# A change to a kernel

A Trainium2 kernel in Tile. Each change is traced through the code before it is run; then its result is given, and at the end why.

## The inputs

From the reference program:

~~~python
D_MODEL = 1024
BATCH = 1
SEQ = 1024
DEPTH = 1
N_META = 16
S5_WIDTH = D_MODEL // 2
S5_GROUP = 16
S5_GROUPS = S5_WIDTH // S5_GROUP
S5_STATE = 64
DT_MIN = 1e-3
DT_MAX = 1e-1
M_HEADS = 4
M_DK = D_MODEL // 8
M_DV = D_MODEL // 4
M_QK_WIDTH = M_HEADS * M_DK
M_V_WIDTH = M_HEADS * M_DV
M_CHUNK = 64
CONV_WIDTH = 4
D_FF = 4 * D_MODEL
ALPHA = (2.0 * DEPTH) ** 0.25
BETA = (8.0 * DEPTH) ** -0.25
LN_EPS = 1e-5
IN_SIZES = (S5_WIDTH, M_QK_WIDTH, M_QK_WIDTH, M_V_WIDTH, M_V_WIDTH, M_HEADS, M_HEADS, D_MODEL, D_MODEL)
IN_WIDTH = sum(IN_SIZES)
F_GATE_OFFSET = S5_WIDTH + 2 * M_QK_WIDTH + 2 * M_V_WIDTH + M_HEADS
kernel_name = "hybrid_s5_mlstm_gated_block"
~~~

The reference program's inputs, by name, type and shape:

~~~text
x: float32 [1, 1024, 1024]
meta_tokens: float32 [16, 1024]
ln0_g: float32 [1024]
ln0_b: float32 [1024]
w_in: float32 [1, 1024, 5640]
b_in: float32 [1, 5640]
qk_conv_w: float32 [1, 4, 1024]
qk_conv_b: float32 [1, 1024]
s5_lambda_re: float32 [1, 32, 64]
s5_lambda_im: float32 [1, 32, 64]
s5_log_dt: float32 [1, 32]
s5_b_re: float32 [1, 32, 64, 16]
s5_b_im: float32 [1, 32, 64, 16]
s5_c_re: float32 [1, 32, 16, 64]
s5_c_im: float32 [1, 32, 16, 64]
s5_d: float32 [1, 512]
s5_w_glu: float32 [1, 512, 2048]
m_norm_g: float32 [1, 1024]
m_w_out: float32 [1, 1024, 1024]
w_o: float32 [1, 1024, 1024]
ln1_g: float32 [1, 1024]
ln1_b: float32 [1, 1024]
w_up: float32 [1, 1024, 4096]
b_up: float32 [1, 4096]
w_down: float32 [1, 4096, 1024]
ln2_g: float32 [1, 1024]
ln2_b: float32 [1, 1024]
~~~

## The kernel

This version passes the check below. Parts that the changes do not touch are left out, as marked.

~~~python
import math
from contextlib import ExitStack
import numpy as np
import concourse.bass as bass
import concourse.tile as tile
from concourse import mybir
from concourse._compat import with_exitstack
F32 = mybir.dt.float32
F32R = mybir.dt.float32r
I32 = mybir.dt.int32
AF = mybir.ActivationFunctionType
OP = mybir.AluOpType
P = 128
D = 1024
KT = D // P
SEQ = 1024
META = 16
LEN = SEQ + META
HEADS = 4
DK = 128
DV = 256
NCH = 9
NB = LEN // 8
FF = 4096
ALPHA = 2.0 ** 0.25
EPS = 1e-5
SLOT = 1056
NEG = -1.0e30
FAR = 30000.0
JU, JQ, JK, JO, JGS, JGM = 0, 4, 8, 12, 20, 28
# ... lines 31 to 35 left out
MAGIC = 1.5 * 2 ** 23
ORDER = "q0 q1 v0 q2 v1 o0 o1 q3 v2 o2 o3 u0 u1 u2 u3 v3 o4 o5 o6 o7 g0 g1 g2 g3 g4 g5 g6 g7 m0"
S5_START = "u0"
BLK = ((0, 256), (256, 640), (640, 1040))
HALF = ((0, 512), (512, 1024))
def rows0(t):
    return t * P, P if t < 8 else META
def chunk(c):
    return (0, META) if c == 0 else (META + (c - 1) * P, P)
class Lane:
    def __init__(self):
        self.q = []
        self.at = 0.0
    def add(self, gen):
        self.q.append(gen)
    def run(self, now):
        while self.q and self.at <= now:
            try:
                d = next(self.q[0])
                self.at = (self.at if now == float("inf") else max(self.at, now)) + d
            except StopIteration:
                self.q.pop(0)
    def step(self):
        while self.q:
            try:
                next(self.q[0])
                return
            except StopIteration:
                self.q.pop(0)
    def drain(self):
        self.run(float("inf"))
        self.at = 0.0
# ... lines 68 to 72 left out
):
    nc = tc.nc
    v_, a_, g_, t_ = nc.vector, nc.scalar, nc.gpsimd, nc.tensor
    const = ctx.enter_context(tc.tile_pool(name="const", bufs=1, side="left"))
    big = ctx.enter_context(tc.tile_pool(name="big", bufs=30, side="left"))
    psum = ctx.enter_context(tc.tile_pool(name="psum", bufs=1, space=bass.MemoryType.PSUM))
    dram = ctx.enter_context(tc.tile_pool(name="dram", bufs=1, space=bass.MemoryType.DRAM))
    mid_ctx = ExitStack()
    mid = mid_ctx.enter_context(tc.tile_pool(name="mid", bufs=1, side="left"))
    h8_ctx = ExitStack()
    h8 = h8_ctx.enter_context(tc.tile_pool(name="h8", bufs=1, side="right"))
    def slot(name, dt=F32):
        return big.tile([P, SLOT], dt, tag="s", name=name)
    def mmps(name="mm"):
        return psum.tile([P, 512], F32, tag="mm", bufs=5, name=name)
    def sdps(name="sd"):
        return psum.tile([P, 512], F32, tag="sd", bufs=3, name=name)
    def f32(ap):
        return ap.bitcast(F32)
    def row_bcast(src, n, off=0):
        return bass.AP(tensor=src.tensor, offset=src.offset + off, ap=[[0, P], [1, n]])
    lanes = {"ml": Lane(), "cv": Lane(), "s5": Lane(), "s5c": Lane(), "s5g": Lane()}
    clock = [0.0]
    def pump(dt):
        clock[0] += dt
        for l in lanes.values():
            l.run(clock[0])
    jp = const.tile([P, P], I32, name="jp")
    g_.iota(jp, pattern=[[1, P]], base=0, channel_multiplier=-1)
    ident = const.tile([P, P], F32, name="ident")
    v_.tensor_scalar(ident, jp, 0.0, None, op0=OP.is_equal)
    mask = const.tile([P, P], F32, name="mask")
    v_.tensor_scalar(mask, jp, 0.0, FAR, op0=OP.is_lt, op1=OP.mult)
    eps_t = const.tile([P, 1], F32, name="eps_t")
    v_.memset(eps_t, EPS)
    hpi_t = const.tile([P, 1], F32, name="hpi_t")
    v_.memset(hpi_t, math.pi / 2)
    ln0t = const.tile([P, 2, KT], F32, name="ln0t")
    bft = const.tile([P, 36], F32, name="bft")
    ln1t = const.tile([P, 2, KT], F32, name="ln1t")
    bupt = const.tile([P, 32], F32, name="bupt")
    convt = const.tile([P, 8, 5], F32, name="convt")
    mngt = const.tile([P, 8], F32, name="mngt")
    def rsqrt(var, n, pre, pool):
        y = pool.tile([P, 16], F32, tag="rs_y", bufs=4, name=pre + "y")[:, :n]
        u = pool.tile([P, 16], F32, tag="rs_u", bufs=4, name=pre + "u")[:, :n]
        a_.activation(y, var, AF.Sqrt, bias=eps_t[:, 0:1])
        v_.reciprocal(y, y)
        v_.scalar_tensor_tensor(u, var, EPS, y, op0=OP.add, op1=OP.mult)
        v_.tensor_tensor(u, u, y, op=OP.mult)
        v_.tensor_scalar(u, u, -0.5, 1.5, op0=OP.mult, op1=OP.add)
        v_.tensor_tensor(y, y, u, op=OP.mult)
        return y
    def row_stats(src, pre, pool):
        st = pool.tile([P, 2, 6], F32, tag="ln_st", bufs=3, name=pre + "st")
        mv = pool.tile([P, 2], F32, tag="ln_mv", bufs=4, name=pre + "mv")
        for i in range(2):
            v_.bn_stats(st[:, i, :], src[:, i * 512:(i + 1) * 512])
        v_.bn_aggr(mv, st.rearrange("p a b -> p (a b)"))
        return mv, rsqrt(mv[:, 1:2], 1, pre, pool)
    class Job:
        def __init__(self, loads, run):
            self.loads, self.run = loads, run
            self.raw, self.w, self.tag, self.ran = None, None, None, set()
    ring = [None]
    def load_w(job):
        job.raw = []
        for src, n in job.loads:
            r = slot("wraw") if ring[0] is None else ring[0].tile([P, 1024], F32, tag="wr", bufs=3, name="wraw")
            nc.sync.dma_start(r[:, :n], src)
            job.raw.append(r)
# ... lines 144 to 157 left out
    def mm3(ps, terms, every=2):
        n = len(terms)
        dt = 3 * every * max(0.108, ps.shape[-1] / 2400.0)
        for i, (ah, al, bh, bl) in enumerate(terms):
            t_.matmul(ps, ah, bh, start=(i == 0), stop=False)
            t_.matmul(ps, ah, bl, start=False, stop=False)
            t_.matmul(ps, al, bh, start=False, stop=(i == n - 1))
            if i % every == every - 1:
                pump(dt)
    def next_split(jobs, i):
        if i + 1 < len(jobs) and jobs[i + 1].w is None:
            split_w(jobs[i + 1])
    hT_hi = h8.tile([P, KT, LEN], F32R, name="hT_hi")
    hT_lo = h8.tile([P, KT, LEN], F32R, name="hT_lo")
    ah_dr = dram.tile([SEQ, D], F32, name="ah_dr")
    all_jobs = []
    def fm_run(blocks, base, evac, done=None):
        def one(job, bi):
            (wh, wl), = job.w
            c0, c1 = blocks[bi]
            ps = mmps()
            mm3(ps[:, :c1 - c0],
                [(wh[:, k * P:(k + 1) * P], wl[:, k * P:(k + 1) * P],
                  hT_hi[:, k, base + c0:base + c1], hT_lo[:, k, base + c0:base + c1]) for k in range(KT)])
            evac(bi, c0, c1, ps[:, :c1 - c0])
        def run(job):
            for bi in range(len(blocks)):
                if bi in job.ran:
                    continue
                one(job, bi)
                if bi == 0:
                    job.after()
            if done:
                done()
        return run, one
    def fm_job(idx, blocks, base, evac, done=None):
        run, one = fm_run(blocks, base, evac, done)
        all_jobs.append(Job([(wf[idx].rearrange("p k f -> p (k f)"), KT * P)], run))
        all_jobs[-1].one = one
    IF = mid.tile([P, 2, NCH, HEADS], F32, name="IF")
    bift = const.tile([P, 8], F32, name="bift")
    acol = mid.tile([P, 36], F32, name="acol")
    ecol = mid.tile([P, 36], F32, name="ecol")
    grow_dr = dram.tile([36, P], F32, name="grow_dr")
    wrow_dr = dram.tile([36, P], F32, name="wrow_dr")
    QK, VT, HM, HMREADY = {}, {}, {}, set()
    def qk_job(h, isk):
        st = {}
        ci = h + 4 * isk
        def evac(bi, c0, c1, ps):
            if bi == 0:
                st["pre"] = slot("cpre")
                v_.memset(st["pre"][:, 0:3], 0.0)
            a_.activation(st["pre"][:, 3 + c0:3 + c1], ps, AF.Identity, bias=bft[:, JQ + ci:JQ + ci + 1])
        def done():
            lanes["cv"].add(conv_steps(st["pre"]))
        def conv_steps(pre):
# ... lines 215 to 222 left out
            yield 1.2
            r = slot("kT" if isk else "qT")
            v_.scalar_tensor_tensor(r[:, :LEN], y[:, :LEN], DK ** -0.5 if isk else 1.0, pre[:, :LEN],
                                    op0=OP.mult, op1=OP.mult)
            QK[h, isk] = r
            yield 0.5
        fm_job(JQ + ci, BLK, 0, evac, done)
    def v_job(h):
        W = 264 if h == 0 else 256
        if h == 0:
            loads = [(wv0[:, 4 * i:4 * i + 4].rearrange("p k f -> p (k f)"), 4 * W) for i in range(2)]
        else:
            loads = [(wv[h - 1, :, 4 * i:4 * i + 4].rearrange("p k f -> p (k f)"), 4 * W) for i in range(2)]
        def run(job):
            bvt = mid.tile([P, DV], F32, tag="bvt", bufs=1, name="bvt")
# ... lines 238 to 241 left out
            v0 = mid.tile([P, 258], F32, tag="v0", bufs=2, name="v0")
# ... lines 243 to 265 left out
    def gates():
        with ExitStack() as gc:
            pool = [slot("gts"), slot("gts")]
            cnt = [0]
            def gt(name, n=P, rows=36):
                i = cnt[0]
                cnt[0] += 1
                return pool[i // 8][:rows, (i % 8) * P:(i % 8) * P + n]
# ... lines 274 to 295 left out
            row = mid.tile([1, 112], F32, name="row")
            mrow = mid.tile([1, 40], F32, name="mrow")
# ... lines 298 to 323 left out
    def bcast_row(dst, src, h):
        nc.sync.dma_start(dst[:, 0:META], bass.AP(tensor=src.tensor, offset=src.offset + h * P,
                                                  ap=[[0, P], [1, META]]))
        nc.sync.dma_start(dst[:, META:LEN].rearrange("p (c s) -> p c s", s=P),
                          bass.AP(tensor=src.tensor, offset=src.offset + (4 + h) * P,
                                  ap=[[0, P], [4 * P, NCH - 1], [1, P]]))
    def mlstm(h):
# ... lines 331 to 338 left out
        dec = mid.tile([P, 16], F32, tag="dec", bufs=2, name="dec")
# ... lines 340 to 350 left out
        def A(c):
            c0, n = chunk(c)
            if c < NCH - 1:
                ps = sdps("pk")
                t_.transpose(ps[:n, :DK], kT[:, c0:c0 + n], ident)
                kws[c] = mid.tile([P, DK], F32, tag="kw", bufs=2, name="kw")
                a_.activation(kws[c][:n], ps[:n, :DK], AF.Copy, scale=gB[:n, c0 + n - 1:c0 + n])
            if c > 0:
                ps = sdps("pS")
                t_.matmul(ps[:, :P], kT[:, c0:c0 + n], qT[:, c0:c0 + n], start=True, stop=True)
                sws[c] = mid.tile([P, P], F32, tag="sw", bufs=2, name="sw")
                v_.tensor_tensor(sws[c], ps[:, :P], gB[:, c0:c0 + n], op=OP.mult)
        nrm = {}
        def B(c):
# ... lines 365 to 369 left out
            if c < NCH - 1:
                pu = sdps("pu")
                t_.matmul(pu[:, :257], kws[c][:n], vt[c][:n, :257], start=True, stop=True)
                Cs[c + 1] = mid.tile([P, 258], F32, tag="C", bufs=2, name="C")
                if c == 0:
                    v_.tensor_copy(Cs[1][:, :257], pu[:, :257])
                else:
                    v_.scalar_tensor_tensor(Cs[c + 1][:, :257], Cs[c][:, :257], dec[:, c:c + 1], pu[:, :257],
                                            op0=OP.mult, op1=OP.add)
            if c > 0:
                i = (c - 1) % 4
                if i == 0:
                    nrm[(c - 1) // 4] = (slot("hraw"), mid.tile([P, 4, 2], F32, tag="hmv", bufs=2, name="hmv"))
                hraw, mv = nrm[(c - 1) // 4]
                hr = hraw[:, i * DV:(i + 1) * DV]
                dd = mid.tile([P, 2], F32, tag="dd", bufs=3, name="dd")
                st = mid.tile([P, 6], F32, tag="hst", bufs=3, name="hst")
# ... lines 387 to 423 left out
    us_dr = dram.tile([512, 8, NB], F32, name="us_dr")
    ys_dr = dram.tile([4, P, 8, P], F32, name="ys_dr")
    def u_job(i):
        st = {}
        def evac(bi, c0, c1, ps):
            if bi == 0:
                st["u"] = slot("uT")
            o = st["u"][:, :LEN].rearrange("p (j c) -> p c j", j=8)
            a_.activation(o[:, c0 // 8:c1 // 8, :], ps.rearrange("p (c j) -> p c j", j=8), AF.Identity,
                          bias=bft[:, JU + i:JU + i + 1])
        def done():
            nc.sync.dma_start(us_dr[i * P:(i + 1) * P].rearrange("p j c -> p (j c)"), st["u"][:, :LEN])
            UD.add(i)
            lanes["s5c"].add(s5_consts(i))
            lanes["s5"].add(s5_batch(i))
# ... lines 439 to 456 left out
    def cmul(eng, orr, oi, ar, ai, br, bi, t1, t2):
        eng.tensor_tensor(t1, ar, br, op=OP.mult)
        eng.tensor_tensor(t2, ai, bi, op=OP.mult)
        eng.tensor_tensor(orr, t1, t2, op=OP.subtract)
        eng.tensor_tensor(t1, ar, bi, op=OP.mult)
        eng.tensor_tensor(t2, ai, br, op=OP.mult)
        eng.tensor_tensor(oi, t1, t2, op=OP.add)
    def s5_pre():
        def t16(name):
            return mid.tile([P, 16], F32, name="s5_" + name)
        lam = mid.tile([P, 3, 16], F32, name="s5_lam")
# ... lines 468 to 472 left out
        dtl = mid.tile([32, 16], F32, name="s5_d")
        nc.sync.dma_start(dtl, s5d)
        S5["d"] = dtl
        eye = mid.tile([32, 16], F32, name="s5_eye")
        S5["eye"] = eye
        v_.tensor_tensor(eye, ident[:32, 0:16], ident[:32, 16:32], op=OP.add)
        S5["ni"] = mid.tile([P, 16], I32, name="s5_ni")
# ... lines 480 to 503 left out
        E = es[:, 0:288].rearrange("p (r e q) -> p r e q", r=2, q=16)
        ER = es[:, 288:544].rearrange("p (r e q) -> p r e q", r=2, q=16)
# ... lines 506 to 511 left out
        p8 = mid.tile([P, 2, 16], F32, name="s5_p8")
# ... lines 513 to 546 left out
        def v3(ap):
            return ap.rearrange("p (a b) -> p a b", b=16)
# ... lines 549 to 554 left out
    GEL = {}
    def s5_consts(b):
        E, ER = S5["E"], S5["ER"]
        q0 = 4 * b
        def B4(ri):
            return S5["bb"][:, ri * 256 + q0 * 16:ri * 256 + (q0 + 4) * 16].rearrange("p (q h) -> p q h", h=16)
        def C4(ri):
            return S5["bc"][:, 512 + ri * 256 + q0 * 16:512 + ri * 256 + (q0 + 4) * 16].rearrange(
                "p (q h) -> p q h", h=16)
        def E4(x, ri):
            return x[:, ri, :, q0:q0 + 4].rearrange("p e q -> p q e")
        Pt, tm = slot("s5P"), slot("s5tm")
        sh = [P, 4, 8, 16]
        def v4(ap):
            return ap.rearrange("p (q e h) -> p q e h", q=4, h=16)
# ... lines 570 to 598 left out
        BD = [Rr[:, 576:704].rearrange("p (q g h) -> p q g h", q=4, h=16),
# ... lines 600 to 631 left out
        T = slot("s5T")
# ... lines 633 to 650 left out
    def u_load(b):
        U = slot("s5U")
        uv = U[:, :8 * NB].rearrange("p (g c) -> p g c", g=8)
        for j in range(8):
            src = us_dr[b * P:(b + 1) * P, j, :].rearrange("(g h) c -> h g c", h=16)
            nc.sync.dma_start(uv[16 * j:16 * j + 16], src)
        S5["u", b] = U
        return U
    def s5_batch(b):
        U = S5["u", b] if ("u", b) in S5 else u_load(b)
# ... lines 661 to 666 left out
        Z = slot("s5Z")
# ... lines 668 to 693 left out
        def mid4(ap):
            return ap.rearrange("p (q c) -> p q c", q=4)[:, :, 1:129]
# ... lines 696 to 710 left out
        Y = slot("s5Y")
# ... lines 712 to 744 left out
    HMO = {}
    hm_dr = dram.tile([KT, P, D], F32, name="hm_dr")
    def o_job(f):
        def evac(bi, c0, c1, ps):
            if bi == 0:
                o_job.s = slot("osig")
            a_.activation(o_job.s[:, c0:c1], ps, AF.Sigmoid, bias=bft[:, JO + f:JO + f + 1])
            v_.tensor_tensor(HM[f][:, c0:c1], HM[f][:, c0:c1], o_job.s[:, c0:c1], op=OP.mult)
        def done():
            nc.sync.dma_start(hm_dr[f], HM.pop(f)[:, :D])
        fm_job(JO + f, HALF, META, evac, done)
    def hmo_load():
        rs = {}
        for k in range(KT + 2):
            if k < KT:
                rs[k] = slot("hmr")
                nc.sync.dma_start(rs[k][:, :D], hm_dr[k])
            if k >= 2:
                HMO[k - 2] = split_act(rs.pop(k - 2), "hmo")
            yield 0.6
    def split_act(src, name, n=1024):
        hi, lo = slot(name + "h", F32R), slot(name + "l", F32R)
        a_.activation(hi[:, :n], src[:, :n], AF.Copy)
        v_.tensor_tensor(lo[:, :n], src[:, :n], f32(hi[:, :n]), op=OP.subtract)
        return hi, lo
    MIX, SG, SGM = {}, {}, {}
    def gs_job(f):
        def evac(bi, c0, c1, ps):
            if bi == 0:
                SG[f] = slot("sgs")
            a_.activation(SG[f][:, c0:c1], ps, AF.Sigmoid, bias=bft[:, JGS + f:JGS + f + 1])
        fm_job(JGS + f, HALF, META, evac)
    def glu_job(f):
        def run(job):
# ... lines 779 to 785 left out
            for zz in (1, 0):
                for bi, (c0, c1) in enumerate(HALF):
# ... lines 788 to 793 left out
                    if zz:
                        a_.activation(z2[:, c0:c1], ps, AF.Sigmoid)
                        if bi == 0:
                            job.after()
                    else:
                        v_.tensor_tensor(z2[:, c0:c1], ps, z2[:, c0:c1], op=OP.mult)
                        v_.tensor_tensor(MIX[f][:, c0:c1], z2[:, c0:c1], MIX[f][:, c0:c1], op=OP.mult)
        all_jobs.append(Job([(wglu[f].rearrange("p k z f -> p (k z f)"), 1024)], run))
    def gm_job(f):
        def evac(bi, c0, c1, ps):
            if bi == 0:
                SGM[f] = slot("sgm")
            a_.activation(SGM[f][:, c0:c1], ps, AF.Sigmoid, bias=bft[:, JGM + f:JGM + f + 1])
        fm_job(JGM + f, HALF, META, evac)
# ... lines 808 to 825 left out
    def ln0_load(t):
        c0, n = rows0(t)
        xt = slot("x0")
        if t == 0:
            nc.sync.dma_start(xt[:META, :D], meta)
            nc.sync.dma_start(xt[META:, :D], x[0:P - META, :])
        else:
            nc.sync.dma_start(xt[:n, :D], x[c0 - META:c0 - META + n, :])
        return xt
    def mm_one(job, bi):
        job.one(job, bi)
        job.ran.add(bi)
    def ln0_pipe(xs, jobs):
        L, lo_todo, blocks = {}, [], []
        ready = {1: 0, 4: 1, 8: 2}
        for it in range(NCH + 2):
            A, B, C = it, it - 1, it - 2
# ... lines 843 to 855 left out
                def ev(k):
                    v_.tensor_scalar(h3[:, k, :n], pss[k // 4][:, (k % 4) * P:(k % 4) * P + n],
                                     ln0t[:, 0, k:k + 1], ln0t[:, 1, k:k + 1], op0=OP.mult, op1=OP.add)
                vq = [lambda k=k: ev(k) for k in (2, 3, 7)]
            if B >= 0 and B < NCH:
                nB = rows0(B)[1]
                mv, y, u = L.pop(B)
                v_.reciprocal(y, y)
            if A < NCH:
                nA = rows0(A)[1]
                xa = xs[A]
                st = mid.tile([P, 2, 6], F32, tag="ln_st", bufs=3, name="st0")
                v_.bn_stats(st[:nA, 0, :], xa[:nA, 0:512])
            if B >= 0 and B < NCH:
                v_.scalar_tensor_tensor(u, mv[:nB, 1:2], EPS, y, op0=OP.add, op1=OP.mult)
            if A < NCH:
                v_.bn_stats(st[:nA, 1, :], xa[:nA, 512:1024])
            if B >= 0 and B < NCH:
                v_.tensor_tensor(u, u, y, op=OP.mult)
            if A < NCH:
                mvA = mid.tile([P, 2], F32, tag="ln_mv", bufs=4, name="mv0")
                v_.bn_aggr(mvA[:nA], st[:nA].rearrange("p a b -> p (a b)"))
                yA = mid.tile([P, 16], F32, tag="rs_y", bufs=4, name="y0")[:nA, :1]
                uA = mid.tile([P, 16], F32, tag="rs_u", bufs=4, name="u0")[:nA, :1]
                a_.activation(yA, mvA[:nA, 1:2], AF.Sqrt, bias=eps_t[:nA, 0:1])
                L[A] = (mvA, yA, uA)
            if vq:
                vq.pop(0)()
            if B >= 0 and B < NCH:
                v_.tensor_scalar(u, u, -0.5, 1.5, op0=OP.mult, op1=OP.add)
            if vq:
                vq.pop(0)()
            if B >= 0 and B < NCH:
                v_.tensor_tensor(y, y, u, op=OP.mult)
            if vq:
                vq.pop(0)()
            if B >= 0 and B < NCH:
                v_.tensor_scalar(xs[B][:nB, :D], xs[B][:nB, :D], mv[:nB, 0:1], y, op0=OP.subtract, op1=OP.mult)
            if C >= 0:
                a_.activation(hT_hi[:, :, c0:c0 + n], h3[:, :, :n], AF.Copy)
                g_.tensor_tensor(hT_lo[:, :, c0:c0 + n], h3[:, :, :n], f32(hT_hi[:, :, c0:c0 + n]), op=OP.subtract)
            if lo_todo:
                lo_todo.pop(0)()
            if it < len(jobs):
                lo_todo.append(split_w(jobs[it], True))
            if blocks:
                mm_one(*blocks.pop(0))
            if C in ready and ready[C] < 2:
                blocks += [(j, ready[C]) for j in jobs]
        for bb in blocks:
            mm_one(*bb)
    def ln0_ah(t, xt):
        c0, n = rows0(t)
        r = META if t == 0 else 0
        g_.tensor_tensor(xt[:n, :D], xt[:n, :D], gB0[:n, :D], op=OP.mult)
        g_.tensor_tensor(xt[:n, :D], xt[:n, :D], bB0[:n, :D], op=OP.add)
        nc.sync.dma_start(ah_dr[c0 - META + r:c0 - META + n, :], xt[r:n, :D])
    for w in ORDER.split():
        n, i = w[0], int(w[1:])
        if n == "q":
            qk_job(i, 0)
            qk_job(i, 1)
        elif n == "v":
            v_job(i)
        elif n == "u":
            u_job(i)
        elif n == "o":
            o_job(i)
        elif n == "g":
            gs_job(i)
        else:
            gm_job(i)
        all_jobs[-1].tag = w
    for f in range(KT):
        glu_job(f)
    NM = 1
    for f in range(KT):
        if f + NM < KT:
            gm_job(f + NM)
        if f == 0:
            all_jobs[-1].tag = "hmo"
        ym_job(f)
    for i, j in enumerate(all_jobs):
        j.after = (lambda i=i: next_split(all_jobs, i))
    xs = {}
    for t in range(3):
        xs[t] = ln0_load(t)
    for t in (0, 1, 2, 3):
        load_w(all_jobs[t])
        xs[3 + t] = ln0_load(3 + t)
    nc.sync.dma_start(convt, conv)
    nc.sync.dma_start(mngt, mng)
    nc.sync.dma_start(bift, row_bcast(bif, 8))
    xs[7], xs[8] = ln0_load(7), ln0_load(8)
    with tc.manual_schedule():
        ln0_pipe(xs, all_jobs[:4])
    nc.sync.dma_start(gB0[:, :D], row_bcast(ln0r, D, 0))
    nc.sync.dma_start(bB0[:, :D], row_bcast(ln0r, D, D))
    g_.tensor_scalar(gB0[:, :D], gB0[:, :D], ALPHA, None, op0=OP.mult)
    g_.tensor_scalar(bB0[:, :D], bB0[:, :D], ALPHA, None, op0=OP.mult)
    for t in range(NCH):
        ln0_ah(t, xs.pop(t))
    nc.sync.dma_start(ln1t, ln1)
    nc.sync.dma_start(bupt, bup)
    jobs = all_jobs
    for i, j in enumerate(jobs):
        if j.raw is None and j.w is None:
            load_w(j)
        if j.w is None:
            split_w(j)
        if j.ran:
            next_split(jobs, i)
        for d in (1, 2):
            if i + d < len(jobs) and jobs[i + d].raw is None and jobs[i + d].w is None:
                load_w(jobs[i + d])
        if j.tag == S5_START:
            lanes["s5c"].add(s5_pre())
        if j.tag and j.tag[0] == "o":
            while int(j.tag[1:]) not in HMREADY:
                lanes["cv"].drain()
                lanes["ml"].step()
        if j.tag == "hmo":
            for l in lanes.values():
                l.drain()
            mid_ctx.close()
            ring_ctx = ExitStack()
            ring[0] = ring_ctx.enter_context(tc.tile_pool(name="ring", bufs=1, side="left"))
            lanes["s5"].add(hmo_load())
        j.run(j)
        j.w = None
    ring_ctx.close()
    ext_ctx = ExitStack()
    ext = ext_ctx.enter_context(tc.tile_pool(name="ext", bufs=1, side="left"))
    wo_hi = h8.tile([P, KT, LEN], F32R, tag="hT_hi", name="wo_hi")
    wo_lo = h8.tile([P, KT, LEN], F32R, tag="hT_lo", name="wo_lo")
    for k in range(KT):
        r = slot("woraw")
        nc.sync.dma_start(r[:, :D], wo[k * P:(k + 1) * P, :])
        a_.activation(wo_hi[:, k, :D], r[:, :D], AF.Copy)
        v_.tensor_tensor(wo_lo[:, k, :D], r[:, :D], f32(wo_hi[:, k, :D]), op=OP.subtract)
    g1B = ext.tile([P, D], F32, tag="e", bufs=3, name="g1B")
    b1B = ext.tile([P, D], F32, tag="e", bufs=3, name="b1B")
    nc.sync.dma_start(g1B, row_bcast(ln1r, D, 0))
    nc.sync.dma_start(b1B, row_bcast(ln1r, D, D))
    g_.tensor_scalar(g1B, g1B, ALPHA, None, op0=OP.mult)
    g_.tensor_scalar(b1B, b1B, ALPHA, None, op0=OP.mult)
    MH, ACC, H1 = {}, {}, {}
    def mix_split(t):
        hi, lo = slot("mxh", F32R), slot("mxl", F32R)
        for k in range(KT):
            a_.activation(hi[:, k * P:(k + 1) * P], MIX[k][:, t * P:(t + 1) * P], AF.Copy)
            v_.tensor_tensor(lo[:, k * P:(k + 1) * P], MIX[k][:, t * P:(t + 1) * P],
                             f32(hi[:, k * P:(k + 1) * P]), op=OP.subtract)
        MH[t] = (hi, lo)
    def ah_load(t):
        ACC[t] = slot("acc")
        nc.sync.dma_start(ACC[t][:, :D], ah_dr[t * P:(t + 1) * P, :])
    def wo_mm(t):
        hi, lo = MH.pop(t)
        for c0, c1 in HALF:
            ps = mmps()
            mm3(ps, [(hi[:, k * P:(k + 1) * P], lo[:, k * P:(k + 1) * P], wo_hi[:, k, c0:c1], wo_lo[:, k, c0:c1])
                     for k in range(KT)])
            v_.tensor_tensor(ACC[t][:, c0:c1], ps, ACC[t][:, c0:c1], op=OP.add)
    def ln1_norm(t):
        acc = ACC[t]
        mv, y = row_stats(acc, "l1", const)
        v_.tensor_scalar(acc[:, :D], acc[:, :D], mv[:, 0:1], y, op0=OP.subtract, op1=OP.mult)
    def ln1_tr(t):
        acc = ACC[t]
        hf = slot("hf")
        h4 = hf[:, :D].rearrange("p (k s) -> p k s", k=KT)
        half, cc = t // 4, (t % 4) * P
        if t % 4 == 0:
            H1[half] = [(slot("h1h", F32R), slot("h1l", F32R)) for _ in range(4)]
        for kk in range(2):
            ps = sdps("ln1")
            for i in range(4):
                t_.transpose(ps[:, i * P:(i + 1) * P], acc[:, (kk * 4 + i) * P:(kk * 4 + i + 1) * P], ident)
            for i in range(4):
                k = kk * 4 + i
                if i < 2:
                    a_.activation(h4[:, k, :], ps[:, i * P:(i + 1) * P], AF.Identity, scale=ln1t[:, 0, k:k + 1],
                                  bias=ln1t[:, 1, k:k + 1])
                else:
                    v_.tensor_scalar(h4[:, k, :], ps[:, i * P:(i + 1) * P], ln1t[:, 0, k:k + 1],
                                     ln1t[:, 1, k:k + 1], op0=OP.mult, op1=OP.add)
            for kp in range(2):
                hi, lo = H1[half][2 * kk + kp]
                k = 4 * kk + 2 * kp
                o_h = hi[:, :D].rearrange("p (a s) -> p a s", a=2)[:, :, cc:cc + P]
                o_l = lo[:, :D].rearrange("p (a s) -> p a s", a=2)[:, :, cc:cc + P]
                a_.activation(o_h, h4[:, k:k + 2, :], AF.Copy)
                v_.tensor_tensor(o_l, h4[:, k:k + 2, :], f32(o_h), op=OP.subtract)
    def ln1_acc(t):
        g_.tensor_tensor(ACC[t][:, :D], ACC[t][:, :D], g1B, op=OP.mult)
        g_.tensor_tensor(ACC[t][:, :D], ACC[t][:, :D], b1B, op=OP.add)
    NT = FF // P
    ffn = [None]
    WU, WD, ACT = {}, {}, {}
    def up_load(i):
        if i < 1:
            WU[i] = slot("wur0")[:, :D]
            nc.sync.dma_start(WU[i], wup[i].rearrange("p k f -> p (k f)"))
            return
        r = ffn[0].tile([P, D], F32, tag="wur", bufs=2, name="wur")
        nc.sync.dma_start(r, wup[i].rearrange("p k f -> p (k f)"))
        WU[i] = r
    def up_split(i):
        r = WU[i]
        if i < 1:
            hi, lo = slot("wuh0", F32R)[:, :D], slot("wul0", F32R)[:, :D]
        else:
            hi = ffn[0].tile([P, D], F32R, tag="wuh", bufs=2, name="wuh")
            lo = ffn[0].tile([P, D], F32R, tag="wul", bufs=2, name="wul")
        a_.activation(hi, r, AF.Copy)
        v_.tensor_tensor(lo, r, f32(hi), op=OP.subtract)
        WU[i] = (hi, lo)
    def dn_load(i):
        r = ffn[0].tile([P, D], F32, tag="wdr", bufs=2, name="wdr")
        nc.sync.dma_start(r, wdn[i * P:(i + 1) * P, :])
        WD[i] = r
    def dn_split(i):
        r = WD[i]
        hi = ffn[0].tile([P, D], F32R, tag="wdh", bufs=4, name="wdh")
        lo = ffn[0].tile([P, D], F32R, tag="wdl", bufs=4, name="wdl")
        a_.activation(hi, r, AF.Copy)
        v_.tensor_tensor(lo, r, f32(hi), op=OP.subtract)
        WD[i] = (hi, lo)
    def up_mm(i, which=(0, 1)):
        hi, lo = WU[i]
        if 0 in which:
            ACT[i] = slot("acth", F32R), slot("actl", F32R)
        ah, al = ACT[i]
        for bi, (c0, c1) in enumerate(HALF):
            if bi not in which:
                continue
            ps = mmps()
            terms = []
            for k in range(KT):
                th, tl = H1[bi][k // 2]
                s = slice((k % 2) * 512, (k % 2) * 512 + 512)
                terms.append((hi[:, k * P:(k + 1) * P], lo[:, k * P:(k + 1) * P], th[:, s], tl[:, s]))
            mm3(ps, terms)
            r = ext.tile([P, D], F32, tag="e", bufs=3, name="relu")
            a_.activation(r[:, 0:512], ps, AF.Relu, bias=bupt[:, i:i + 1])
            v_.tensor_tensor(r[:, 512:1024], r[:, 0:512], r[:, 0:512], op=OP.mult)
            a_.activation(ah[:, c0:c1], r[:, 512:1024], AF.Copy)
            v_.tensor_tensor(al[:, c0:c1], r[:, 512:1024], f32(ah[:, c0:c1]), op=OP.subtract)
        if 1 in which:
            WU.pop(i)
    def dn_mm(b, nb, last):
        n = 0
        for t in range(8):
            for c0, c1 in HALF:
                ps = mmps() if n % 8 < 5 else sdps()
                n += 1
                terms = []
                for i in range(b, b + nb):
                    ah, al = ACT[i]
                    wh, wl = WD[i]
                    terms.append((ah[:, t * P:(t + 1) * P], al[:, t * P:(t + 1) * P], wh[:, c0:c1], wl[:, c0:c1]))
                mm3(ps, terms)
                v_.tensor_tensor(ACC[t][:, c0:c1], ps, ACC[t][:, c0:c1], op=OP.add)
            if last:
                tail(t)
    fin = {}
    def tail(t):
        acc = ACC[t]
        mv, y = row_stats(acc, "l2", const)
        for c0, c1 in HALF:
            v_.scalar_tensor_tensor(acc[:, c0:c1], acc[:, c0:c1], mv[:, 0:1], fin["g"][:, c0:c1],
                                    op0=OP.subtract, op1=OP.mult)
        for c0, c1 in HALF:
            if t == 7:
                v_.scalar_tensor_tensor(acc[:, c0:c1], acc[:, c0:c1], y, fin["b"][:, c0:c1],
                                        op0=OP.mult, op1=OP.add)
            else:
                a_.activation(acc[:, c0:c1], acc[:, c0:c1], AF.Copy, scale=y)
                g_.tensor_tensor(acc[:, c0:c1], acc[:, c0:c1], fin["b"][:, c0:c1], op=OP.add)
            nc.sync.dma_start(out[t * P:(t + 1) * P, c0:c1], acc[:, c0:c1])
    mix_split(0)
    mix_split(1)
    ah_load(0)
    for t in range(8):
        if t + 1 < 8:
            ah_load(t + 1)
        wo_mm(t)
        if t == 0:
            for tt in range(2, 8):
                mix_split(tt)
            MIX.clear()
        ln1_norm(t)
        if t > 0:
            ln1_tr(t - 1)
            ln1_acc(t - 1)
        if t == 4:
            up_load(0)
        if t == 6:
            up_split(0)
    h8_ctx.close()
    ffn[0] = ctx.enter_context(tc.tile_pool(name="ffn", bufs=1, side="right"))
    up_load(1)
    up_mm(0, (0,))
    ln1_tr(7)
    ln1_acc(7)
    dn_load(0)
    dn_load(1)
    for i in range(NT):
        if i + 1 < NT:
            up_split(i + 1)
        if i + 2 < NT:
            up_load(i + 2)
        dn_split(i)
        if i + 2 < NT:
            dn_load(i + 2)
        if i == NT - 1:
            fin["g"], fin["b"] = slot("g2B"), slot("b2B")
            nc.sync.dma_start(fin["g"][:, :D], row_bcast(ln2r, D, 0))
            nc.sync.dma_start(fin["b"][:, :D], row_bcast(ln2r, D, D))
        up_mm(i, (1,) if i < 1 else (0, 1))
        if i % 2 == 0 and 2 <= i < NT - 2:
            dn_mm(i - 2, 2, False)
            for ii in (i - 2, i - 1):
                ACT.pop(ii)
                WD.pop(ii)
    H1.clear()
    dn_mm(NT - 4, 4, True)
    ext_ctx.close()
_IN_SHAPES = None
def _lay_out(inputs):
    a = {k: np.asarray(v) for k, v in inputs.items()}
    def tiles(w):
        k, n = w.shape
        return np.ascontiguousarray(w.reshape(k // P, P, n // P, P).transpose(2, 1, 0, 3))
    def cols(vec):
        return np.ascontiguousarray(vec.reshape(-1, P).T)
    w, b = a["w_in"][0], a["b_in"][0]
    feat = np.r_[0:1536, 2560:3584, 3592:5640]
    vcol = w[:, 1536:2560].reshape(KT, P, HEADS, DV).transpose(2, 1, 0, 3)
    gate = w[:, 3584:3592].reshape(KT, P, 8).transpose(1, 0, 2)
    g = {}
    g["x"] = a["x"][0]
    g["meta"] = a["meta_tokens"]
    g["ln0"] = np.stack([cols(a["ln0_g"]), cols(a["ln0_b"])], 1)
    g["wf"] = tiles(w[:, feat])
    g["bf"] = cols(b[feat])
    g["wv0"] = np.concatenate([vcol[0], gate], 2)
    g["wv"] = vcol[1:]
    g["bv"] = b[1536:2560]
    g["bif"] = b[3584:3592]
    g["conv"] = np.concatenate([a["qk_conv_w"][0], a["qk_conv_b"][0][None]], 0).reshape(5, 8, P).transpose(2, 1, 0)
    g["wglu"] = a["s5_w_glu"][0].reshape(4, P, 2, KT, P).transpose(3, 1, 0, 2, 4)
    g["mng"] = cols(a["m_norm_g"][0])
    g["wmo"] = tiles(a["m_w_out"][0])
    g["wo"] = a["w_o"][0]
    g["ln1"] = np.stack([cols(a["ln1_g"][0]), cols(a["ln1_b"][0])], 1)
    g["ln1r"] = np.concatenate([a["ln1_g"], a["ln1_b"]], 0)
    g["wup"] = tiles(a["w_up"][0])
    g["bup"] = cols(a["b_up"][0])
    g["wdn"] = a["w_down"][0]
    g["ln2r"] = np.concatenate([a["ln2_g"], a["ln2_b"]], 0)
    g["ln0r"] = np.stack([a["ln0_g"], a["ln0_b"]], 0)
    def pairs(z):
        return z.reshape((16, 2, 64) + z.shape[2:]).swapaxes(0, 1).swapaxes(1, 2).reshape((P, 16) + z.shape[2:])
    ldt = np.repeat(a["s5_log_dt"][0][:, None], 64, 1)
    g["s5l"] = np.stack([pairs(a["s5_lambda_re"][0]), pairs(a["s5_lambda_im"][0]), pairs(ldt)], 1)
    g["s5b"] = np.stack([pairs(a["s5_b_re"][0]), pairs(a["s5_b_im"][0])], 1).reshape(P, 512)
    g["s5c"] = np.stack([pairs(a["s5_c_re"][0].swapaxes(1, 2)), pairs(a["s5_c_im"][0].swapaxes(1, 2))],
                        1).reshape(P, 512)
    g["s5d"] = a["s5_d"][0].reshape(16, 32).T
    return {k: np.ascontiguousarray(z) for k, z in g.items()}
_ORDER = ["x", "meta", "ln0", "wf", "bf", "wv0", "wv", "bv", "bif", "conv", "wglu", "mng", "wmo", "wo", "ln1", "ln1r",
          "wup", "bup", "wdn", "ln2r", "ln0r", "s5l", "s5b", "s5c", "s5d"]
def kernel(**inputs):
    import concourse.bacc as _bacc
    from concourse.bass_utils import run_bass_kernel_spmd as _run
    laid = _lay_out(inputs)
    nc = _bacc.Bacc("TRN2", target_bir_lowering=False, num_devices=1)
    arrays, args = {}, []
    for name in _ORDER:
        z = laid[name]
        arrays[f"in_{name}_dram"] = z
        args.append(nc.dram_tensor(f"in_{name}_dram", z.shape, mybir.dt.from_np(z.dtype), kind="ExternalInput").ap())
    args.append(nc.dram_tensor("out_0_dram", (SEQ, D), F32, kind="ExternalOutput").ap())
    with tile.TileContext(nc, schedule_with_timeline_sim=True) as tc:
        decoder_block(tc, *args)
    r = _run(nc, [arrays], core_ids=[0])
    return r.results[0]["out_0_dram"].reshape(1, SEQ, D)
~~~

## The check

Each version is built for the chip and then run in the instruction-level simulator with its race detector on. The run must end, and the outputs must be finite and agree with the reference within bounds. A version can fail by a data race, a semaphore race, a deadlock, NaN or inf, wrong values, a read of memory that it has not written, or a refusal by the build. The simulator fills memory that was never written with NaN and refuses most reads of bytes that still belong to an earlier tile. Tile gives a tile its slot at its first write; tiles of one tag take their slots in the order in which the code first writes them, while other ready work may be reordered; a deadlock over slots is found when the kernel is built. The race detector takes semaphore waits and drains, with what follows from them, as order. Queue order serves between TensorE's matmuls and transposes, except in the row-tile case below; on another engine it does not order a compute instruction's write after an earlier compute instruction's read, whatever the distance. It also counts as data races, when nothing orders them, two engines on one PSUM bank and 32-partition quadrant, reads included; two matmuls from different row tiles of one tiling mode into one bank and quadrant; and two Pool instructions in which different Q7 cores both read or both write the same 16 partitions, the cores being counted from each operand's start partition. A wait on an engine's compute instruction covers its earlier compute instructions. Most reads of SBUF or PSUM bytes last written under another tensor's name are refused, padding included.

## Change 1, to the kernel above

~~~diff
--- before.py
+++ after.py
@@ -1054,7 +1054,7 @@
     ffn = [None]
     WU, WD, ACT = {}, {}, {}
     def up_load(i):
-        if i < 1:
+        if i < 2:
             WU[i] = slot("wur0")[:, :D]
             nc.sync.dma_start(WU[i], wup[i].rearrange("p k f -> p (k f)"))
             return
@@ -1063,7 +1063,7 @@
         WU[i] = r
     def up_split(i):
         r = WU[i]
-        if i < 1:
+        if i < 2:
             hi, lo = slot("wuh0", F32R)[:, :D], slot("wul0", F32R)[:, :D]
         else:
             hi = ffn[0].tile([P, D], F32R, tag="wuh", bufs=2, name="wuh")
@@ -1085,7 +1085,11 @@
     def up_mm(i, which=(0, 1)):
         hi, lo = WU[i]
         if 0 in which:
-            ACT[i] = slot("acth", F32R), slot("actl", F32R)
+            if i == 1:
+                ACT[i] = (ffn[0].tile([P, D], F32R, tag="wdh", bufs=4, name="acth"),
+                          ffn[0].tile([P, D], F32R, tag="wdl", bufs=4, name="actl"))
+            else:
+                ACT[i] = slot("acth", F32R), slot("actl", F32R)
         ah, al = ACT[i]
         for bi, (c0, c1) in enumerate(HALF):
             if bi not in which:
@@ -1149,20 +1153,20 @@
         if t > 0:
             ln1_tr(t - 1)
             ln1_acc(t - 1)
-        if t == 4:
-            up_load(0)
-        if t == 6:
-            up_split(0)
+        if t in (5, 6):
+            up_load(t - 5)
+        if t in (6, 7):
+            up_split(t - 6)
     h8_ctx.close()
     ffn[0] = ctx.enter_context(tc.tile_pool(name="ffn", bufs=1, side="right"))
-    up_load(1)
     up_mm(0, (0,))
+    up_mm(1, (0,))
     ln1_tr(7)
     ln1_acc(7)
     dn_load(0)
     dn_load(1)
     for i in range(NT):
-        if i + 1 < NT:
+        if 1 < i + 1 < NT:
             up_split(i + 1)
         if i + 2 < NT:
             up_load(i + 2)
@@ -1173,7 +1177,7 @@
             fin["g"], fin["b"] = slot("g2B"), slot("b2B")
             nc.sync.dma_start(fin["g"][:, :D], row_bcast(ln2r, D, 0))
             nc.sync.dma_start(fin["b"][:, :D], row_bcast(ln2r, D, D))
-        up_mm(i, (1,) if i < 1 else (0, 1))
+        up_mm(i, (1,) if i < 2 else (0, 1))
         if i % 2 == 0 and 2 <= i < NT - 2:
             dn_mm(i - 2, 2, False)
             for ii in (i - 2, i - 1):
~~~

### Trace

1. The diff, hunk by hunk.
- `up_load`: `i < 2` now takes `slot("wur0")`, so raw weight 1 moves from `ffn` tag `wur` to `big` tag `s`.
- `up_split`: `i < 2` puts the hi and lo halves of weight 1 in tag `s` instead of `wuh`/`wul`.
- `up_mm`: `ACT[1]` moves from tag `s` to `ffn` tags `wdh`/`wdl` (bufs=4, shape [P, 1024]).
- `wo` loop: `up_load(0)` at t=5 and `up_load(1)` at t=6; `up_split(0)` at t=6 and `up_split(1)` at t=7.
- After `h8_ctx.close()`: `up_load(1)` is gone, and `up_mm(1, (0,))` stands before `ln1_tr(7)`.
- Main loop: `1 < i + 1 < NT` skips `up_split(1)`.
- Main loop: `up_mm(i, (1,) if i < 2 ...)` runs only block 1 for i=1.

2. Coverage and names. `WU[1]` is written by the DMA at t=6 and split at t=7 by `up_split(1)`. In the main loop i=0 skips the split, i=1 splits 2, and i=30 splits 31. Raw 2 is loaded at i=0 and raw 31 at i=29. Block 0 of i=1 runs early and block 1 at i=1; `WU.pop(1)` comes only with block 1. `ffn[0]` is set before `up_mm(1, (0,))` asks for `ACT[1]`. No name is read before it is written.

3. Does block 0 read finished data? `up_mm(1, (0,))` reads `H1[0]`, columns 0:512 of each k, written by `ln1_tr(0)` to `ln1_tr(3)`. The last of these is issued at t=4, so the data are there.

4. Shapes and operands. `ACT[1]` is [P, 1024] F32R. `up_mm` writes `ah[:, c0:c1]` up to 1024, and `dn_mm` reads up to column 8*128 = 1024. In bounds, with the same dtype and engines as before.

5. Tags `wdh`/`wdl` with four buffers. First writes run `ACT[1]`, WD0, WD1, WD2, which makes four at i=2. `dn_mm(0, 2)` then reads ACT0, ACT1, WD0 and WD1, and lets three of them go before WD3 is written at i=3. Its operands need nothing later than i=1, so these tags raise no cycle.

6. Tag `e`, three buffers. `g1B` and `b1B` live until `ln1_acc(7)`, and the third serves `relu`. The `relu` of `up_mm(0, (0,))` is released by its own square and copies, then the one of `up_mm(1, (0,))` takes it. No dependence on `ln1_acc(7)`. Closed.

7. Tag `s`, thirty buffers, during the `wo` loop.
- t=5, after `ln1_tr(4)` starts: ACC0..6 = 7, MH6 and MH7 = 4, H1 both halves = 16 (four hi/lo pairs each), `hf` = 1, `wur0` = 1. Sum 29.
- t=6: ACC 8, MH7 2, H1 16, two raws, `wuh0`/`wul0` of weight 0 = 2. Sum 30, once `hf` of `ln1_tr(5)` is released by its own reads.
- t=7: `wo_mm(7)` lets MH7 go and raw 0 goes after its split. `hf` of `ln1_tr(6)` comes and goes. At `up_split(1)`: 8 + 16 + raw 1 + 4 = 29.
These fit.

8. Tag `s` after the loop. Raw 1 is released by the split: 8 ACC + 16 H1 + 4 (weights 0 and 1) = 28. `up_mm(0, (0,))` first-writes `acth`/`actl` of ACT0: 30. `up_mm(1, (0,))` takes none from this tag. Then `ln1_tr(7)` does `hf = slot("hf")`, whose first write is `a_.activation(h4[:, k, :], ...)`. That is the 31st.

9. Can one of the thirty be released without `hf`?
- Weight 0: last read in `up_mm(0, (1,))`, whose moving operand is `th[:, s]` from `H1[1]`, 512 columns wide. Columns 384:512 of each k part are `cc = (7 % 4) * P` and are written by `ln1_tr(7)` from `h4`, that is from `hf`.
- Weight 1: last read in `up_mm(1, (1,))`, with the same operand.
- ACT0: last read in `dn_mm(0, 2, False)` for t=7, columns 896:1024, written by `up_mm(0, (1,))`. It waits on `hf` too.
- ACC0..7: read and rewritten by every `dn_mm` and by `tail`, all behind the same data.
- `H1[0]`: last read in `up_mm(31)` block 0. ACT tiles 2 and up are in tag `s`, and their first writes follow `hf` in code order. The main loop's weight splits past `ffn`'s two buffers also wait on earlier blocks 1.
- `H1[1]`: written by `ln1_tr(7)` itself.
Every release lies behind the first write of `hf`.

10. Is the count of thirty trustworthy, given the passing code's end? At i=31 the old code has ACC 8 + H1 16 + ACT28..30 6 = 30 and still asks for `g2B` and `b2B`. There the block 0 matmuls of `up_mm(31)` write PSUM and need no new `s` tile, so they can run ahead and release the eight tiles of `H1[0]`. The count therefore agrees with bufs=30. No similar escape exists at `hf`: each candidate in step 9 needs `hf` data or a tile later in the same tag.

11. The same place before the change: ACC 8 + H1 16 + weight 0 2 + ACT0 2 = 28, and `hf` makes 29. The change adds two tiles net (weight 1 hi and lo), since `ACT[1]` was not yet live there. That gives 31 of 30. Reordering does not help, because first writes within tag `s` keep code order and ACT0 precedes `hf`.

12. Other hazards. PSUM use by `up_mm(1, (0,))` is one more `mm` tile in rotation, evacuated by `relu` before reuse. `ffn` bufs are unchanged, so its space does not grow. The lines left out, such as `split_w` and `ym_job`, concern earlier phases; any tile they still held could only worsen the count.

13. Weighing. Data flow, names and space all hold. The one fault is certain on every schedule: `hf` of `ln1_tr(7)` waits for a slot that can be released only after `ln1_tr(7)` has written `H1[1]`. The forecast is a slot deadlock, expected to be found when the kernel is built.

Verdict before the run: it deadlocks (chance of passing: 4 in 100).

### Result

The version deadlocked.

~~~text
DeadlockException: Deadlock detected!
Tile wur_8653 (needed by I-8654, InstDMACopy from kernel.py::1062) is waiting for a slot of tag 'wur' (without tag= or offset=, a tile's tag is its name) of pool 'ffn' (bufs=2); all of that tag's slots are held by wur_8377, wur_8579.
Tile hf_8260 (needed by I-8266, InstActivation from kernel.py::1038) is waiting for a slot of tag 's' of pool 'big' (bufs=30); all of that tag's slots are held by acc_7309, acc_7311, acc_7487, acc_7592, acc_7689, acc_7786, acc_7883, acc_7990, acth_8196, actl_8197, h1h_7556, h1h_7558, h1h_7560, h1h_7562, h1h_7952, h1h_7954, h1h_7956, h1h_7958, h1l_7557, h1l_7559, h1l_7561, h1l_7563, h1l_7953, h1l_7955, h1l_7957, h1l_7959, wuh0_8089, wuh0_8188, wul0_8090, wul0_8189.
Tile wuh_8575 (needed by I-8577, InstActivation from kernel.py::1071) is waiting for a slot of tag 'wuh' (without tag= or offset=, a tile's tag is its name) of pool 'ffn' (bufs=2); all of that tag's slots are held by wuh_8331, wuh_8373.
Tile wdh_8581 (needed by I-8583, InstActivation from kernel.py::1082) is waiting for a slot of tag 'wdh' (without tag= or offset=, a tile's tag is its name) of pool 'ffn' (bufs=4); all of that tag's slots are held by acth_8228, wdh_8295, wdh_8337, wdh_8379.
Tile wdr_8585 (needed by I-8586, InstDMACopy from kernel.py::1076) is waiting for a slot of tag 'wdr' (without tag= or offset=, a tile's tag is its name) of pool 'ffn' (bufs=2); all of that tag's slots are held by wdr_8341, wdr_8383.
If the tiles on a line above must be live at the same time, raise bufs= for their tag or give some of them another tag.
  line 1245, in kernel: with tile.TileContext(nc, schedule_with_timeline_sim=True) as tc:
~~~

## Trying a fix

Steps 8 to 11 found it: `hf_8260`, first written by I-8266, is the 31st tile of tag `s`, whose 30 slots hold 8 `acc`, 16 `h1h`/`h1l`, 4 `wuh0`/`wul0` and `acth_8196`/`actl_8197`. The `wur`, `wuh`, `wdh` and `wdr` lines follow from it.

~~~diff
--- before.py
+++ after.py
@@ -1024,5 +1024,8 @@
     def ln1_tr(t):
         acc = ACC[t]
-        hf = slot("hf")
+        if t < 7:
+            hf = slot("hf")
+        else:
+            hf = ffn[0].tile([P, D], F32, tag="wdr", bufs=2, name="hf")
         h4 = hf[:, :D].rearrange("p (k s) -> p k s", k=KT)
         half, cc = t // 4, (t % 4) * P
~~~

Tag `s` stays at 30 while `hf` takes one of the two `wdr` slots, of the same size, before `dn_load(0)`. It needs only `ACC[7]` and is released by its own splits, so `dn_load(1)` merely waits. `ACT[2]` then takes slots released by weight 0 or 1. `ffn` grows by nothing. Left are the mixed `wdh`/`wdl` tags, where `dn_mm(0, 2, False)` releases three tiles before WD3, and any fault the deadlock hid. Chance of passing: 90 in 100.

The patched version passed the check.

The run confirms that the slot deadlock is gone and that no second fault lay behind it; the patched version was not run on a chip. The patch cures the fault: tag `s` keeps its thirty tiles, and the early load, split and block 0 of weight 1 all remain. It gives up an overlap: the DMA of `dn_load(0)` cannot take its slot before the first write of `hf` in `ln1_tr(7)`, and the DMA of `dn_load(1)` must wait until `hf` or the tile of `dn_load(0)` is released. The printed code shows no other place to mend.

## Why change 1 failed

The deciding rule is the check's statement that a tile gets its slot at its first write and that tiles of one tag are first written in code order. Applied to the code, it puts `ACT[0]` ahead of `hf = slot("hf")` in `ln1_tr(7)`. Before the change the lines were protected by one spare slot: the halves of weight 1 lay in `wuh`/`wul`, so `hf` was tile 29 of 30.

On a chip. The build stops while the instructions are being ordered, so no program exists and nothing reaches a chip.

The trace in hindsight. The forecast was right and by the real cause. Steps 8 and 9 decided it: thirty live tiles, then a check of each possible release. The holder list agrees with step 8, and step 5's four `wdh` tiles are also in the message. The counts of steps 7, 10 and 11 hold when recounted.

One clause of step 9 is too wide: `dn_mm(0, 2, False)` for t=0 to 3 reads only the block 0 columns of `ACT[0]` and `ACT[1]`, so not every `dn_mm` access to `ACC` lies behind `hf`. The last reads of the `ACC` tiles, in `tail`, do, so the conclusion on releases stands.

The message settles the doubt in step 10 on the count of thirty. The verdict rested on no left-out line: step 12 sets `split_w` and `ym_job` aside, and the list shows none of their tiles held. The trace named no second fault, and the patched version showed none.

To carry over. When a change hoists work above a tile's first write and parks its operands in the same tag, count the live tiles at that first write. Then ask of each holder whether its last reader needs data that the waiting tile produces.
